# A change to a kernel

A Trainium2 kernel in raw Bass. Each change is traced through the code before it is run; then its result is given, and at the end why.

## The inputs

From the reference program:

~~~python
D_MODEL = 1024
BATCH = 1
SEQ = 1024
DEPTH = 1
DEC_BATCH = 8
DEC_SEQ = 4
PAST_LEN = 1024
PAGE_SIZE = 128
NSA_HEADS = 8
NSA_GROUPS = 2
NSA_HPG = NSA_HEADS // NSA_GROUPS
HEAD_DIM = 64
CMP_STRIDE = 16
CMP_LEN = 2 * CMP_STRIDE
CMP_HID = HEAD_DIM
SLC_BLOCK = 64
N_SEL = 16
WINDOW = 512
Q_BLOCK = 128
GLA_HEADS = 4
GLA_DK = 64
GLA_DV = 128
GLA_GATE_RANK = 16
GLA_TAU = 16.0
GLA_CHUNK = 64
D_FF = -(-8 * D_MODEL // (3 * 256)) * 256
EPS = 1e-6
NSA_Q = NSA_HEADS * HEAD_DIM
NSA_KV = 2 * NSA_GROUPS * HEAD_DIM
NSA_GATE = 3 * NSA_HEADS
GLA_QK = GLA_HEADS * GLA_DK
GLA_V = GLA_HEADS * GLA_DV
SPLIT_SIZES = (NSA_Q, NSA_KV, NSA_KV, NSA_KV, NSA_GATE, GLA_QK, GLA_QK, GLA_V, GLA_GATE_RANK, GLA_V, 2 * D_MODEL)
SPLIT_POINTS = tuple(int(s) for s in np.cumsum(SPLIT_SIZES)[:-1])
D_IN = sum(SPLIT_SIZES)
kernel_name = 'hybrid_nsa_gla_adaln_decoder_step'
~~~

The reference program's inputs, by name, type and shape:

~~~text
x_prompt: float32 [1, 1024, 1024]
x_sample: float32 [8, 4, 1024]
cache_cmp_kv: float32 [1, 80, 128, 2, 2, 64]
cache_slc_kv: float32 [1, 80, 128, 2, 2, 64]
state_win_kv: float32 [1, 8, 512, 2, 2, 64]
state_gla: float32 [1, 8, 4, 64, 128]
page_table: int32 [8, 8]
c_prompt: float32 [1, 1024]
c_sample: float32 [8, 1024]
w_ada: float32 [1, 1024, 6144]
b_ada: float32 [1, 6144]
g_pre_mix: float32 [1, 1024]
g_post_mix: float32 [1, 1024]
w_in: float32 [1, 1024, 4904]
cmp_w1_k: float32 [1, 2048, 64]
cmp_b1_k: float32 [1, 64]
cmp_w2_k: float32 [1, 64, 64]
cmp_pe_k: float32 [1, 32, 64]
cmp_w1_v: float32 [1, 2048, 64]
cmp_b1_v: float32 [1, 64]
cmp_w2_v: float32 [1, 64, 64]
cmp_pe_v: float32 [1, 32, 64]
w_gla_a2: float32 [1, 16, 256]
b_gla_a: float32 [1, 256]
gla_norm_g: float32 [1, 128]
w_nsa_o: float32 [1, 512, 1024]
w_gla_o: float32 [1, 512, 1024]
w_out: float32 [1, 1024, 1024]
g_pre_ffn: float32 [1, 1024]
g_post_ffn: float32 [1, 1024]
w_ff_gate: float32 [1, 1024, 2816]
w_ff_up: float32 [1, 1024, 2816]
w_ff_down: float32 [1, 2816, 1024]
~~~

## The kernel

This version passes the check below. Parts that the changes do not touch are left out, as marked.

~~~python
from contextlib import ExitStack
import numpy as np
import concourse.bacc as bacc
import concourse.bass as bass
from concourse import mybir
from concourse.bass_utils import run_bass_kernel_spmd
F32 = mybir.dt.float32
I32 = mybir.dt.int32
ALU = mybir.AluOpType
ACT = mybir.ActivationFunctionType
X = mybir.AxisListType.X
P = 128
D = 1024
KD = D // P
SEQ = 1024
QT = SEQ // P
NB = 8
DS = 4
ST = NB * DS
T = SEQ + ST
TT = QT + 1
NW = T // 3
NN = 3
PAST = 1024
PAGE = 128
NPAGE = PAST // PAGE
WIN = 512
HD = 64
HP = 4
GD = 2 * HD
GDK = 64
GDV = 128
GH = 4
# ... lines 34 to 37 left out
NCOND = 1 + NB
EPS = 1e-6
# ... lines 40 to 57 left out
Z_Q, Z_KC, Z_KS, Z_KW, Z_QG, Z_KG, Z_VC, Z_VS, Z_VW, Z_VG, ZU = 0, 4, 5, 6, 7, 9, 11, 12, 13, 14, 18
Z_TAIL = Z_VS
SH1, SC1, GA1, SH2, SC2, GA2 = (8 * i for i in range(6))
V_BADA, V_GPRE, V_GPOST, V_GPRE2, V_GPOST2, V_GNORM, V_B1K, V_B1V, V_N = 0, 48, 56, 64, 72, 80, 81, 82, 83
# ... lines 62 to 66 left out
def allocate(nc, ctx):
# ... lines 68 to 71 left out
    def sem(name):
        return nc.alloc_semaphore(name)
    m.sb, m.sem = sb, sem
    m.ps = ctx.enter_context(nc.psum_tensor("ps", [P, 8, 512], F32))
    m.ring = sb("ring", [P, SLOTS, KD, P])
# ... lines 77 to 80 left out
    m.big = sb("big", [P, at[5]])
    m.zT = m.big[:, 0:at[1]].rearrange("p (u t) -> p u t", t=T)
# ... lines 83 to 91 left out
    m.vecT = sb("vecT", [P, V_N])
    m.peT = sb("peT", [P, 64])
    m.ident = sb("ident", [P, P])
# ... lines 95 to 100 left out
    m.w2 = sb("compress_w2", [P, 2, P])
    m.cbias = sb("compress_bias", [P, 2])
# ... lines 103 to 105 left out
    m.cvt = held[0:64, 576:576 + (1 + NB) * GD].rearrange("p (b n) -> p b n", n=GD)
    z = m.zT[:, :, :].rearrange("p a b -> p (a b)")
    m.tail = z[:, Z_TAIL * T:ZU * T]
    m.vgf = m.vg[:, :, :, :].rearrange("p i h v -> p (i h v)")
    m.midw = z[:, Z_QG * T:Z_VC * T]
    m.w_in = [sem(f"weights_in_slot{i}") for i in range(SLOTS)]
    m.w_used = sem("weight_units_used")
    m.loads = [0] * SLOTS
    m.used = 0
    return m
def w_block(w, col, rows=D, n=P):
    return w.rearrange("(k p) n -> p k n", p=P)[:, :rows // P, col:col + n]
def dyn_block(w, unit):
    return w.rearrange("(k p) n -> p k n", p=P)[:, :, bass.ds(unit * P, P)]
def product(pe, out, w, rhs, first=True, last=True):
    nk = w.shape[1]
# ... lines 122 to 130 stand in the diff
def load_ada_unit(e, m, I, unit, slot, done):
    e.dma_start(m.ring[:, slot], dyn_block(I["w_ada"][0], unit)).then_inc(done, 16)
def modulation(m, dve, sums, a, b, step):
    def col(v, n=8):
        return m.vecT[:, v:v + n].unsqueeze(2).to_broadcast([P, n, NCOND])
    dve.tensor_tensor(m.modT[:, a:b, :], sums.rearrange("p (u c) -> p u c", c=NCOND),
# ... lines 137 to 147 left out
def load_first_layer(sp, w, to, g, done):
    r = slice(64 * g, 64 * g + 64)
    sp.dma_start(to[r, :, r], w[0].rearrange("(t d) h -> d t h", d=HD)).then_inc(done, 16)
def gelu_act(act, sums, x, u, bias, r, cmp_mm, g_act, g_dve):
    act.wait_ge(cmp_mm, r + 1)
    act.activation(x, sums, ACT.Identity, bias=bias).then_inc(g_act, 1)
    act.wait_ge(g_dve, 4 * r + 3 if isinstance(r, int) else r * 4 + 3)
    act.activation(u, u, ACT.Tanh, scale=0.7978845608028654).then_inc(g_act, 1)
def gelu_dve(dve, x, u, h, r, g_act, g_dve):
    dve.wait_ge(g_act, r * 2 + 1)
    dve.tensor_tensor(u, x, x, ALU.mult).then_inc(g_dve, 1)
    dve.wait_ge(g_dve, r * 4 + 1)
    dve.tensor_scalar(u, u, 0.044715, 1.0, ALU.mult, ALU.add).then_inc(g_dve, 1)
    dve.wait_ge(g_dve, r * 4 + 2)
    dve.tensor_tensor(u, u, x, ALU.mult).then_inc(g_dve, 1)
    dve.wait_ge(g_act, r * 2 + 2)
    dve.scalar_tensor_tensor(out=h, in0=u, scalar=1.0, in1=x, op0=ALU.add, op1=ALU.mult).then_inc(g_dve, 1)
def stage_prepare(m, I, O):
    nc, ps = m.nc, m.ps
    xs = m.zT[:, 0:9, 0:D]
    rows = m.work[:, 0:P]
    pes = m.work[0:64, P:2 * P]
    cr = m.work[0:NCOND, 1024:2048]
    junk = m.work[:, 2400:2400 + D]
# ... lines 172 to 193 stand in the diff
        @block.sync
        def _(sp):
            sp.dma_start(m.pt[:, :], I["page_table"].rearrange("b j -> (b j)").unsqueeze(0)).then_inc(pt_in, 16)
            for r0, a, n in ((V_BADA, I["b_ada"], 48), (V_GPRE, I["g_pre_mix"], 8), (V_GPOST, I["g_post_mix"], 8),
                             (V_GPRE2, I["g_pre_ffn"], 8), (V_GPOST2, I["g_post_ffn"], 8)):
                sp.dma_start(rows[r0:r0 + n, :], a.rearrange("o (a b) -> (o a) b", b=P)).then_inc(vec_in, 16)
            sp.dma_start(rows[V_GNORM:V_GNORM + 1, :], I["gla_norm_g"]).then_inc(vec_in, 16)
            for half in range(2):
                c = slice(half * HD, (half + 1) * HD)
                sp.dma_start(rows[V_B1K:V_B1K + 1, c], I["cmp_b1_k"]).then_inc(vec_in, 16)
                sp.dma_start(rows[V_B1V:V_B1V + 1, c], I["cmp_b1_v"]).then_inc(vec_in, 16)
                sp.dma_start(pes[0:32, c], I["cmp_pe_k"][0]).then_inc(vec_in, 16)
# ... lines 206 to 237 stand in the diff
            pool.memset(m.ident[:, :], 0.0).then_inc(id0, 1)
            pool.wait_ge(id0, 1)
            pool.affine_select(out=m.ident[:, :], in_=m.ident[:, :], compare_op=ALU.not_equal, fill=1.0, base=0,
# ... lines 241 to 243 left out
            for kv in range(2):
                for w in (w1[kv], m.w2[:, kv:kv + 1, :]):
                    for g in range(2):
                        if n >= 2:
                            pool.wait_ge(w_set, n - 1)
                        pool.memset(w[64 * g:64 * g + 64, :, 64 - 64 * g:128 - 64 * g], 0.0).then_inc(w_set, 1)
                        n += 1
        @block.tensor
        def _(pe):
            pe.wait_ge(id0, 2)
            pe.wait_ge(vec_in, 16 * 14)
            pe.transpose(ps[:, 6, 0:V_N], rows[0:V_N, :], m.ident[0:V_N, 0:V_N])
            pe.transpose(ps[:, 6, 128:192], pes, m.ident[0:64, 0:64])
            pe.wait_ge(c_in, 32)
            for k in range(KD):
                ins = pe.transpose(ps[:, 6, 256 + 16 * k:256 + 16 * k + NCOND], cr[:, k * P:(k + 1) * P],
                                   m.ident[0:NCOND, 0:NCOND])
            ins.then_inc(rows_T, 1)
# ... lines 262 to 311 stand in the diff
            ins.then_inc(xT_done, 1)
        @block.scalar
# ... lines 314 to 348 stand in the diff
                    act.wait_ge(xT_done, g + 1)
                    act.activation(m.hT[:, j, half * 512:(half + 1) * 512], ps[:, g % 4, :], ACT.Identity,
                                   bias=m.modT[:, SH1 + j, 0:1], scale=m.modT[:, SC1 + j, 0:1]).then_inc(ev_act, 1)
        @block.vector
        def _(dve):
            dve.memset(ss, 1.0).then_inc(ms_done, 1)
            dve.wait_ge(rows_T, 1)
            dve.tensor_copy(m.vecT[:, :], ps[:, 6, 0:V_N]).then_inc(rows_out, 1)
            dve.tensor_copy(m.peT[:, :], ps[:, 6, 128:192]).then_inc(rows_out, 1)
# ... lines 358 to 396 stand in the diff
                if g % 2 == 1:
                    dve.wait_ge(xT_done, g + 1)
                    dve.tensor_scalar(m.hT[:, j, half * 512:(half + 1) * 512], ps[:, g % 4, :],
# ... lines 400 to 402 left out
            hs = m.hT[:, :, SEQ:T].rearrange("p j (b s) -> p j b s", s=DS)
            pss = ps[:, 4, 0:KD * ST].rearrange("p (j b s) -> p j b s", b=NB, s=DS)
            dve.tensor_tensor(hs, pss, per_batch(m, SC1), ALU.mult).then_inc(mod_step, 1)
# ... lines 406 to 412 stand in the diff
    for g in range(2):
        sp.dma_start(m.ring[:, slot, :, g * HD:(g + 1) * HD],
                     w_block(I["w_in"][0], C_Q + (4 * g + u) * HD, n=HD)).then_inc(m.w_in[slot], 16)
def stage_project(m, I, O):
    nc, ps = m.nc, m.ps
# ... lines 418 to 426 left out
    w_in = I["w_in"][0]
# ... lines 428 to 431 left out
    def stores(i):
        n = P if i < QT else ST
        def rows(name, half):
            if i < QT:
                a = O[name + "_p"][0, 0].rearrange("t a g d -> t (a g d)")
                first = i * P if name != "win" else i * P - (SEQ - WIN)
                return a[first:first + P, half * GD:(half + 1) * GD]
            a = O[name + "_s"][0].rearrange("b t a g d -> b t (a g d)")
            return a[:, WIN - DS:WIN, half * GD:(half + 1) * GD] if name == "win" else a[:, :, half * GD:(half + 1) * GD]
# ... lines 441 to 446 left out
    with nc.Block() as block:
        @block.sync
        def _(sp):
            sp.wait_ge(narrow_pad, 1)
            sp.dma_start(narrow[:, :, 0:RANK], w_block(w_in, C_AG, n=RANK)).then_inc(narrow_in, 16)
            sp.dma_start(narrow[:, :, 32:56], w_block(w_in, C_GN, n=24)).then_inc(narrow_in, 16)
            for u in range(2, ZU):
                sp.wait_ge(m.w_used, u0 + u - 1)
                if u < QU:
                    load_query_unit(sp, m, I, u, u % 2)
                else:
                    sp.dma_start(m.ring[:, u % 2], w_block(w_in, cols[u - QU])).then_inc(m.w_in[u % 2], 16)
            for i in range(TT):
                sp.wait_ge(rows_act, i + 1)
                sp.wait_ge(rows_dve, 2 * i + 2)
                for to, src in stores(i):
                    sp.dma_start(to, src).then_inc(rows_out[i % 2], 16)
# ... lines 464 to 474 left out
        def _(pe):
# ... lines 476 to 483 left out
            with pe.Fori(0, QU // 2) as it:
                for s in range(2):
                    pe.wait_ge(m.w_in[s], it * 32 + 16 * (l0[s] + 2))
                    unit(it, s).then_inc(m.w_used, 1)
            with pe.Fori(0, ZO // 2) as it:
                for s in range(2):
                    pe.wait_ge(m.w_in[s], it * 16 + 16 * (l0[s] + QU + 1))
# ... lines 491 to 568 left out
    m.loads = [l0[0] + QU + ZO // 2, l0[1] + QU + ZO // 2] + l0[2:]
def keep(pool, done, ap, pattern, base, mult):
    ins = pool.affine_select(out=ap, in_=ap, compare_op=ALU.is_ge, fill=0.0, base=base, pattern=pattern,
                             channel_multiplier=mult)
    return ins
def stage_gla(m, I, O):
    nc, ps = m.nc, m.ps
    tail = m.zT[:, Z_TAIL:ZU, :].rearrange("p a b -> p (a b)")
    ogf = m.oglaT[:, :, :].rearrange("p a b -> p (a b)")
    W = m.work
# ... lines 579 to 581 left out
    S = tail[:, 0:17 * GDV].rearrange("p (c v) -> p c v", v=GDV)
# ... lines 583 to 597 left out
    ss, ms, rec, rstd = (W[:, 64 * i:64 * i + TT * GH] for i in range(4))
# ... lines 599 to 616 left out
    with nc.Block() as block:
# ... lines 618 to 635 left out
        def _(pool):
# ... lines 637 to 651 left out
            first = [(tri.rearrange("p (c t) -> p c t", c=2), [[64, 2], [1, 64]], 0, -1),
# ... lines 653 to 679 left out
        def _(pe):
# ... lines 681 to 695 left out
            for p in range(2):
# ... lines 697 to 717 left out
                def sums(i):
                    for hh in range(2):
                        r = slice(64 * hh, 64 * hh + 64)
                        bank = 4 + 2 * (i % 2) + hh
                        v = m.vg[:, i, 2 * p + hh, :]
                        for a in range(2):
                            pe.matmul(ps[:, bank, 0:P], am[:, i % 2, (2 * hh + a) * P:(2 * hh + a + 1) * P], v, start=a == 0, stop=False)
                        for c in range(2):
                            ins = pe.matmul(ps[64 * c:64 * c + 64, bank, 0:P],
                                            q[r, i * P + 64 * c:i * P + 64 * c + 64], S[r, 2 * i + c, :], start=False, stop=True)
                    ins.then_inc(o_mm, 1)
# ... lines 729 to 773 left out
        def _(act):
# ... lines 775 to 785 left out
            for p in range(2):
                half = lambda a, h: a[:, 0:SEQ].rearrange("p (c h t) -> p c h t", h=2, t=32)[:, :, h, :]
# ... lines 788 to 824 left out
        def _(dve):
# ... lines 826 to 845 left out
            for p in range(2):
# ... lines 847 to 864 left out
                half = lambda a, h: a[:, 0:SEQ].rearrange("p (c h t) -> p c h t", h=2, t=32)[:, :, h, :]
# ... lines 866 to 919 left out
                dve.tensor_tensor(S0, S0, decay[:, 16:24].unsqueeze(2).to_broadcast([P, NB, GDV]), ALU.mult).then_inc(smp, 1)
# ... lines 921 to 930 left out
            dve.wait_ge(nrm, TT)
            dve.tensor_scalar(ms, ss, 1.0 / GDV, EPS, ALU.mult, ALU.add).then_inc(nrm, 1)
            dve.wait_ge(nrm, TT + 1)
            dve.reciprocal(rec, ms).then_inc(nrm, 1)
            dve.wait_ge(sq, TT + 1)
# ... lines 936 to 940 left out
def stage_compress(m, I, O):
    nc, ps = m.nc, m.ps
    w1 = [first_layer_in_ring(m), m.tail[:, 0:4096].rearrange("p (t h) -> p t h", h=P)]
    kt = [m.work[:, 1024 * i:1024 * (i + 1)].rearrange("p (t n) -> p t n", t=CS) for i in range(2)]
    x, u, h = ([m.midw[:, 128 * i + 64 * kv:128 * i + 64 * kv + 63] for kv in range(2)] for i in range(3))
    w_set, w_ok = m.sem("prompt_block_diagonal_zeroed"), m.sem("prompt_value_weights_in")
    kt_done, cmp_mm = m.sem("prompt_tokens_laid_out"), m.sem("prompt_compress_sums")
    g_act, g_dve, out_mm = m.sem("prompt_gelu_by_act"), m.sem("prompt_gelu_by_dve"), m.sem("prompt_compressed_products")
    with nc.Block() as block:
        @block.sync
        def _(sp):
            sp.wait_ge(w_set, 2)
# ... lines 953 to 955 left out
        def _(pool):
            for g in range(2):
                pool.memset(w1[1][64 * g:64 * g + 64, :, 64 - 64 * g:128 - 64 * g], 0.0).then_inc(w_set, 1)
        @block.tensor
        def _(pe):
            for kv in range(2):
                if kv:
                    pe.wait_ge(w_ok, 32)
                pe.wait_ge(kt_done, 2)
# ... lines 965 to 967 left out
                ins.then_inc(cmp_mm, 1)
            for kv in range(2):
                pe.wait_ge(g_dve, 4 * kv + 4)
# ... lines 971 to 974 left out
                ins.then_inc(out_mm, 1)
        @block.scalar
        def _(act):
            act.activation(kt[1].rearrange("p t n -> p n t"),
                           m.zT[:, Z_VC, 0:SEQ].rearrange("p (n t) -> p n t", t=CS), ACT.Copy).then_inc(kt_done, 1)
            for kv in range(2):
                gelu_act(act, ps[:, kv, 0:63], x[kv], u[kv], m.cbias[:, kv:kv + 1], kv, cmp_mm, g_act, g_dve)
        @block.vector
        def _(dve):
            dve.wait_ge(kt_done, 1)
            dve.tensor_copy(kt[0].rearrange("p t n -> p n t"),
                            m.zT[:, Z_KC, 0:SEQ].rearrange("p (n t) -> p n t", t=CS)).then_inc(kt_done, 1)
            for kv in range(2):
                gelu_dve(dve, x[kv], u[kv], h[kv], kv, g_act, g_dve)
                dve.wait_ge(out_mm, kv + 1)
# ... lines 990 to 993 left out
def stage_samples(m, I, O):
    nc, ps = m.nc, m.ps
    W, tail = m.work, m.tail
# ... lines 997 to 1009 stand in the diff
    HS, blk = W[:, 1792:1920], W[:, 1920:2048]
    newm = W[:, 2048:2112].rearrange("p (q t) -> p q t", q=NQ)
    winm = W[:, 2112:2116]
# ... lines 1013 to 1018 left out
    hp = W[:, 2600:2666]
    imp, t14, drop = W[:, 2670:2684], W[:, 2690:2704], W[:, 2710:2726]
# ... lines 1021 to 1028 stand in the diff
    k_mm, s_mm, s_ok, ex, r_ok, i_mm = (m.sem("key_tiles_scored"), m.sem("scores_summed"), m.sem("scores_masked"),
                                        m.sem("probabilities_ready"), m.sem("normalised_compressed"),
                                        m.sem("importance_summed"))
    pT, pt_act, pt_dve, pv, on_ok, oT, gated = (m.sem("probabilities_turned"), m.sem("turned_by_act"),
                                                m.sem("turned_by_dve"), m.sem("values_summed"), m.sem("outputs_scaled"),
                                                m.sem("outputs_turned"), m.sem("outputs_gated"))
    seq = [(q, br) for q in range(NQ) for br in range(3)]
    win = I["state_win_kv"][0].rearrange("b (j p) a g d -> p b j (a g d)", p=P)
    KJ = [0, NPAGE, WIN // P]
    ada_used, mod_step = m.sem("modulation_units_used"), m.sem("rest_of_modulation_steps")
    ada_in = [m.sem(f"modulation_unit_in_slot{s}") for s in range(4)]
    mod = ps[:, 7, 0:LATER * NCOND]
    ADA = [4, [2, 3, 3], [1, 1, 1], [1, 1, 1]]
# ... lines 1042 to 1068 stand in the diff
                load_ada_unit(pool, m, I, EARLY + s, s, ada_in[s])
            pool.memset(sel, 0.0).then_inc(c_pool, 1)
            pool.memset(Qf, 0.0).then_inc(c_pool, 1)
# ... lines 1072 to 1078 left out
            pool.affine_select(out=sel, in_=sel, compare_op=ALU.not_equal, fill=1.0, base=0,
                               pattern=[[-8, 3], [-1, HP], [-HP, 2], [0, HD]], channel_multiplier=1).then_inc(c_pool, 1)
# ... lines 1081 to 1089 left out
        def _(pe):
            units = iter(range(LATER))
            def ada(n):
                for _ in range(n):
                    j = next(units)
                    pe.wait_ge(ada_in[j % 4], 16 * (j // 4 + 1))
                    product(pe, mod[:, j * NCOND:(j + 1) * NCOND], m.ring[:, j % 4], lambda k: m.cT[:, k, :]).then_inc(
# ... lines 1097 to 1099 left out
            for k in range(3):
                for h in range(HP):
                    c = (k * HP + h) * ST
                    ins = pe.matmul(ps[:, 0, c:c + ST], sel[:, k, h].rearrange("p g d -> p (g d)"), m.gnT[:, :],
                                    start=True, stop=True)
            ins.then_inc(gates_mm, 1)
# ... lines 1106 to 1115 stand in the diff
                qcols = lambda b: Qf[:, (BQ * q + b) * RB:(BQ * q + b + 1) * RB]
                if br == 0:
                    for b in range(BQ):
                        ins = pe.matmul(ps[rows(b), 0, 0:63], qcols(b), m.ckT[:, 1 + BQ * q + b, 0:63], start=True, stop=True)
                    ins.then_inc(s_mm, 1)
                else:
                    turn_keys(q, br, 0)
                    for b in range(BQ):
                        n = kn(q, br, b)
                        if b + 1 < BQ:
                            turn_keys(q, br, b + 1)
                        pe.wait_ge(kt_act, n + 1)
                        if br == 1:
                            pe.wait_ge(kt_dve, BQ * q + b + 1)
                        for c in range(KJ[br] // 4):
# ... lines 1131 to 1135 left out
                    pe.matmul(ps[:, 2, 0:ST], Qf[:, q * P:(q + 1) * P], m.zT[:, Z_KS + br - 1, SEQ:T], start=True,
# ... lines 1137 to 1145 left out
                for j in range(max(KJ[br], 1)):
                    ins = pe.transpose(ps[0:w, 5 + j // 4, (j % 4) * P:(j % 4 + 1) * P], S[:, j * P:j * P + w], m.ident[:, :])
                if br:
                    ins = pe.transpose(ps[0:ST, 2, P:2 * P], S[:, KJ[br] * P:KJ[br] * P + ST], m.ident[:, :])
                ins.then_inc(pT, 1)
# ... lines 1151 to 1165 stand in the diff
                pe.wait_ge(on_ok, r + 1)
                pe.transpose(ps[:, 2, 2 * P:3 * P], on, m.ident[:, :]).then_inc(oT, 1)
        @block.scalar
        def _(act):
            for r, (q, br) in enumerate(seq):
                if br:
                    for b in range(BQ):
                        n = kn(q, br, b)
                        act.wait_ge(kT, n + 1)
                        if n >= 2:
                            act.wait_ge(k_mm, n - 1)
                        act.activation(KT[n % 2][:, 0:512], ps[:, 3 + 2 * (n % 2), :], ACT.Copy).then_inc(kt_act, 1)
                act.wait_ge(s_ok, r + 1)
                L = 63 if br == 0 else KJ[br] * P + ST
                act.activation(S[:, 0:L], ps[:, 0, 0:63] if br == 0 else S[:, 0:L], ACT.Exp, bias=nmx,
                               accum_out=den).then_inc(ex, 1)
                act.wait_ge(pT, r + 1)
                if br == 0:
                    act.activation(PT[0:63, 0, :], ps[0:63, 5, 0:P], ACT.Copy).then_inc(pt_act, 1)
                else:
                    act.activation(PT[:, 0:4, :], ps[:, 5, :].rearrange("p (j r) -> p j r", j=4), ACT.Copy).then_inc(pt_act, 1)
        @block.vector
        def _(dve):
# ... lines 1189 to 1215 left out
            dve.tensor_copy(gateB, ps[:, 0, 0:384].rearrange("p (k h t) -> p k h t", k=3, h=HP)).then_inc(const_ok, 1)
            for r, (q, br) in enumerate(seq):
                L = 63 if br == 0 else KJ[br] * P + ST
                if br == 1:
                    for b in range(BQ):
                        n = kn(q, br, b)
                        dve.wait_ge(kT, n + 1)
                        if n >= 2:
                            dve.wait_ge(k_mm, n - 1)
                        dve.tensor_copy(KT[n % 2][:, 512:1024], ps[:, 4 + 2 * (n % 2), :]).then_inc(kt_dve, 1)
# ... lines 1226 to 1228 left out
                else:
# ... lines 1230 to 1238 left out
                    dve.tensor_reduce(nmx, S[:, 0:L], X, ALU.max, negate=True).then_inc(s_ok, 1)
# ... lines 1240 to 1278 left out
def stage_attention(m, I, O):
    nc, ps = m.nc, m.ps
    W, tail, vgf = m.work, m.tail, m.vgf
# ... lines 1282 to 1284 left out
    PT = [vgf[:, 2048 + 512 * i:2560 + 512 * i].rearrange("p (j q) -> p j q", j=4) for i in range(4)]
# ... lines 1286 to 1302 left out
    pT, pt, pv = m.sem("piece_turned"), m.sem("piece_copied"), m.sem("piece_summed")
# ... lines 1304 to 1309 left out
    before = lambda w: w - 2 if w >= 2 else -1
    with nc.Block() as block:
# ... lines 1312 to 1329 left out
        def _(pe):
# ... lines 1331 to 1352 left out
            def turn(it, w, a):
                p = p0[w] + a
                piece(pe, pt, it, before(p))
                if a == 0:
                    item(pe, ex, it, w)
                if w == 0:
                    for j in range(4):
                        ins = pe.transpose(ps[:, 4 + p % 2, j * P:(j + 1) * P], Pb[0][:, (4 * a + j) * P:(4 * a + j + 1) * P],
                                           m.ident[:, :])
                else:
                    for j in range(min(4, len(keys[w]) - 4 * a)):
                        ins = pe.transpose(ps[:, 4 + p % 2, j * P:(j + 1) * P],
                                           Pb[w % 2][:, (4 * a + j) * P:(4 * a + j + 1) * P], m.ident[:, :])
                ins.then_inc(pT, 1)
# ... lines 1367 to 1395 left out
            for n in range(2 * HP):
                h, half = n // 2, n % 2
# ... lines 1398 to 1404 left out
        def _(act):
# ... lines 1406 to 1411 left out
            def exps(it, w):
# ... lines 1413 to 1422 left out
                else:
                    n = len(keys[w]) * P
                    act.activation(Pb[w % 2][:, 0:n],
                                   ps[:, 2 * (w % 2):2 * (w % 2) + 2, :].rearrange("p a b -> p (a b)")[:, 0:n], ACT.Exp,
                                   bias=nmx[w % 2], accum_out=den[w % 4]).then_inc(ex, 1)
# ... lines 1428 to 1435 left out
            with act.Fori(0, HP) as it:
                item(act, qk, it, -1)
                for g in range(2):
                    r = slice(64 * g, 64 * g + 64)
                    act.activation(Qs[r, g:g + 1, :], m.zT[r, bass.ds(it, 1), 0:SEQ], ACT.Copy,
                                   scale=HD ** -0.5).then_inc(qs_ok, 1)
# ... lines 1442 to 1522 left out
def stage_merge(m, I, O):
    nc, ps = m.nc, m.ps
    W = m.work
# ... lines 1526 to 1530 left out
    step_mm, sig, mul, bank, add = (m.sem("merge_step_summed"), m.sem("merge_sigmoids"), m.sem("merge_products"),
                                    m.sem("merge_banks_free"), m.sem("merged_written"))
    w_in, w_n, w_g = I["w_in"][0], I["w_nsa_o"][0], I["w_gla_o"][0]
# ... lines 1534 to 1658 left out
    m.loads = [l0[s] + (s < GH) + (3 if s % 3 == 2 else 1) * KD // 2 for s in range(SLOTS)]
def stage_mix(m, I, O):
    nc, ps = m.nc, m.ps
# ... lines 1662 to 1669 left out
    xs = m.vg[0:ST].rearrange("p i h v -> p (i h v)")[:, 0:D]
# ... lines 1671 to 1674 left out
    groups = [(h, k) for h in range(2) for k in range(KD)]
    G = len(groups)
    with nc.Block() as block:
# ... lines 1678 to 1771 left out
        def _(dve):
# ... lines 1773 to 1777 left out
            def rstd():
# ... lines 1779 to 1827 left out
    m.loads = [l0[s] + (KD // 2 if s < 2 else 0) for s in range(SLOTS)]
def stage_ffn_up(m, I, O):
    nc, ps = m.nc, m.ps
# ... lines 1831 to 1890 left out
    m.loads = [l0[s] + (IT if s >= 2 else 0) for s in range(SLOTS)]
# ... lines 1892 to 1896 left out
def stage_ffn_down(m, I, O):
    nc, ps = m.nc, m.ps
# ... lines 1899 to 1902 left out
    rows = [m.guT[:, 0:2, :].rearrange("p u t -> p (u t)")[:, D * i:D * (i + 1)] for i in range(2)]
# ... lines 1904 to 1908 left out
    groups = [(h, k) for h in range(2) for k in range(KD)]
# ... lines 1910 to 2035 left out
def build(nc, I, O, probe=None, upto=len(STAGES)):
# ... lines 2037 to 2046 left out
    arrays, I, O = {}, {}, {}
# ... lines 2048 to 2050 left out
        I[name] = nc.dram_tensor("in_" + name, a.shape, mybir.dt.from_np(a.dtype), kind="ExternalInput").ap()
# ... lines 2052 to 2056 left out
~~~

## The check

Each version is built for the chip and then run in the instruction-level simulator with its race detector on. The run must end, and the outputs must be finite and agree with the reference within bounds. A version can fail by a data race, a semaphore race, a deadlock, NaN or inf, wrong values, a read of memory that it has not written, or a refusal by the build. The simulator fills memory that was never written with NaN and refuses most reads of bytes that still belong to an earlier tile. The race detector takes semaphore waits and drains, with what follows from them, as order. Queue order serves between TensorE's matmuls and transposes, except in the row-tile case below; on another engine it does not order a compute instruction's write after an earlier compute instruction's read, whatever the distance. It also counts as data races, when nothing orders them, two engines on one PSUM bank and 32-partition quadrant, reads included; two matmuls from different row tiles of one tiling mode into one bank and quadrant; and two Pool instructions in which different Q7 cores both read or both write the same 16 partitions, the cores being counted from each operand's start partition. A wait on an engine's compute instruction covers its earlier compute instructions. Most reads of SBUF or PSUM bytes last written under another tensor's name are refused, padding included.

## Change 1, to the kernel above

~~~diff
--- before.py
+++ after.py
@@ -122,9 +122,9 @@
     for k in range(nk):
         ins = pe.matmul(out, w[:, k, :], rhs(k), start=first and k == 0, stop=last and k == nk - 1)
     return ins
-def load_page(sp, m, I, cache, batch, j, half, out, done):
+def load_page(sp, m, I, cache, batch, j, out, done):
     page = sp.value_load(m.pt[0:1, bass.ds(batch * NPAGE + j, 1)], min_val=0, max_val=m.n_pool - 1)
-    src = I[cache][0].rearrange("n t a g d -> n t (a g d)")[bass.ds(page, 1), :, half * GD:(half + 1) * GD]
+    src = I[cache][0].rearrange("n t a g d -> n t (a g d)")[bass.ds(page, 1)]
     sp.dma_start(out, src.rearrange("o t c -> t (o c)")).then_inc(done, 16)
 EARLY = 16
 LATER = 48 - EARLY
@@ -172,22 +172,23 @@
     ss, ms, rec, rstd = (m.work[:, 3432 + 16 * i:3432 + 16 * i + TT] for i in range(4))
     og = m.oglaT[:, :, :].rearrange("p a b -> p (a b)")
     w1 = [a[:, 0:4096].rearrange("p (t h) -> p t h", h=P) for a in (m.vgf, m.tail)]
-    pages = [m.tail[:, 4096 + 1024 * b:5120 + 1024 * b].rearrange("p (j c) -> p j c", c=GD) for b in range(2)]
+    pages = [a.rearrange("p (j c) -> p j c", c=2 * GD) for a in
+             (m.tail[:, 4096:6144], m.midw[:, 9 * T - Z_QG * T:9 * T - Z_QG * T + 2048])]
     kt = og[:, 0:2048].rearrange("p (t b n) -> p t b n", t=CS, b=2)
     x, u, h = (og[:, 2048 + P * i:2048 + P * i + 2 * 63].rearrange("p (b n) -> p b n", b=2) for i in range(3))
     vec_in, c_in, x_in = m.sem("vectors_in"), m.sem("conditions_in"), m.sem("x_in")
     id0, rows_T, rows_out = m.sem("ident_ready"), m.sem("rows_transposed"), m.sem("row_columns_ready")
     mod_step = m.sem("modulation_steps")
     sq_done, ms_done, sqrt_done, xn_done = (m.sem("squares_done"), m.sem("mean_square_steps"), m.sem("rstd_ready"),
-                                            m.sem("x_scaled"))
+                                            [m.sem("even_x_scaled"), m.sem("odd_x_scaled")])
     xT_done, ev_act, ev_dve = m.sem("x_tiles_transposed"), m.sem("h_written_by_act"), m.sem("h_written_by_dve")
     w_set, w_ok = m.sem("block_diagonals_zeroed"), m.sem("compress_weights_in")
     pt_in, pages_in = m.sem("page_table_in"), [m.sem(f"past_pages_in{b}") for b in range(2)]
-    page_free = [m.sem(f"page_buffer_free{b}") for b in range(2)]
+    turned = [m.sem(f"pages_turned{b}") for b in range(2)]
     kt_done, cmp_mm, bias_mm, bias_done = (m.sem("tokens_laid_out"), m.sem("compress_sums"), m.sem("bias_sums"),
                                            m.sem("bias_ready"))
     g_act, g_dve, out_mm = m.sem("gelu_by_act"), m.sem("gelu_by_dve"), m.sem("compressed_products")
-    groups = [(j, h) for j in range(KD) for h in range(2)]
+    groups = [(j, h) for h in range(2) for j in range(KD)]
     NP = NB // 2
     assert 2 * 2 * NP == EARLY
     with nc.Block() as block:
@@ -206,32 +207,27 @@
                 sp.dma_start(pes[32:64, c], I["cmp_pe_v"][0]).then_inc(vec_in, 16)
             sp.dma_start(cr[0:1, :], I["c_prompt"]).then_inc(c_in, 16)
             sp.dma_start(cr[1:NCOND, :], I["c_sample"]).then_inc(c_in, 16)
-            sp.wait_ge(w_set, 4)
-            for g in range(2):
-                load_first_layer(sp, I["cmp_w1_k"], w1[0], g, w_ok)
-                sp.dma_start(m.w2[64 * g:64 * g + 64, 0, 64 * g:64 * g + 64], I["cmp_w2_k"][0]).then_inc(w_ok, 16)
+            for kv, (wa, wb) in enumerate((("cmp_w1_k", "cmp_w2_k"), ("cmp_w1_v", "cmp_w2_v"))):
+                sp.wait_ge(w_set, 4 * kv + 4)
+                for g in range(2):
+                    load_first_layer(sp, I[wa], w1[kv], g, w_ok)
+                    sp.dma_start(m.w2[64 * g:64 * g + 64, kv, 64 * g:64 * g + 64], I[wb][0]).then_inc(w_ok, 16)
             sp.wait_ge(pt_in, 16)
-            def round_(kv, it, first):
+            def pair(it, first):
                 for b in range(2):
                     if not first:
-                        sp.wait_ge(page_free[b], it + NP * kv)
+                        sp.wait_ge(turned[b], it * 2)
                     for j in range(NPAGE):
-                        load_page(sp, m, I, "cache_cmp_kv", it * 2 + b, j, kv, pages[b][:, j, :], pages_in[b])
-                for s in range(2):
+                        load_page(sp, m, I, "cache_cmp_kv", it * 2 + b, j, pages[b][:, j, :], pages_in[b])
+                for s in range(4):
                     if not first:
-                        sp.wait_ge(m.w_used, it * 2 + (2 * NP * kv + s - 1))
-                    load_ada_unit(sp, m, I, it * 2 + (2 * NP * kv + s), s, m.w_in[s])
-            round_(0, 0, True)
+                        sp.wait_ge(m.w_used, it * 4 + (s - 3))
+                    load_ada_unit(sp, m, I, it * 4 + s, s, m.w_in[s])
+            pair(0, True)
             with sp.Fori(1, NP) as it:
-                round_(0, it, False)
-            sp.wait_ge(w_set, 8)
-            for g in range(2):
-                load_first_layer(sp, I["cmp_w1_v"], w1[1], g, w_ok)
-                sp.dma_start(m.w2[64 * g:64 * g + 64, 1, 64 * g:64 * g + 64], I["cmp_w2_v"][0]).then_inc(w_ok, 16)
-            with sp.Fori(0, NP) as it:
-                round_(1, it, False)
+                pair(it, False)
             for s in range(2):
-                sp.wait_ge(m.w_used, EARLY - 2 + s + 1)
+                sp.wait_ge(m.w_used, EARLY - 4 + s + 1)
                 load_query_unit(sp, m, I, s, s)
         @block.gpsimd
         def _(pool):
@@ -262,50 +258,59 @@
             pe.wait_ge(rows_out, 3)
             def turn(kv, it):
                 for b in range(2):
-                    pe.wait_ge(pages_in[b], it * 128 + 128 * (NP * kv + 1))
+                    if kv == 0:
+                        pe.wait_ge(pages_in[b], it * 128 + 128)
                     for j in range(NPAGE):
-                        ins = pe.transpose(ps[:, 2 * b + j // 4, (j % 4) * P:(j % 4 + 1) * P], pages[b][:, j, :],
-                                           m.ident[:, :])
-                    ins.then_inc(page_free[b], 1)
-                for s in range(2):
-                    pe.wait_ge(m.w_in[s], it * 16 + 16 * (NP * kv + 1))
-                    product(pe, ps[:, 7, bass.ds((it * 2 + (2 * NP * kv + s)) * NCOND, NCOND)], m.ring[:, s],
+                        ins = pe.transpose(ps[:, 2 * b + j // 4, (j % 4) * P:(j % 4 + 1) * P],
+                                           pages[b][:, j, kv * GD:(kv + 1) * GD], m.ident[:, :])
+                    ins.then_inc(turned[b], 1)
+                for s in range(2 * kv, 2 * kv + 2):
+                    pe.wait_ge(m.w_in[s], it * 16 + 16)
+                    product(pe, ps[:, 7, bass.ds((it * 4 + s) * NCOND, NCOND)], m.ring[:, s],
                             lambda k: m.cT[:, k, :]).then_inc(m.w_used, 1)
             def sums(kv, it):
-                pe.wait_ge(kt_done, it * 4 + 4 * (NP * kv + 1))
+                pe.wait_ge(kt_done, it * 8 + 4 * (kv + 1))
                 for t in range(CL):
                     ins = pe.matmul(ps[:, 4, 0:2 * 63], w1[kv][:, t, :], kt[:, t % CS, :, t // CS:t // CS + 63],
                                     start=t == 0, stop=t == CL - 1)
                 ins.then_inc(cmp_mm, 1)
             def outs(kv, it):
-                pe.wait_ge(g_dve, it * 4 + 4 * (NP * kv + 1))
+                pe.wait_ge(g_dve, it * 8 + 4 * (kv + 1))
                 if kv == 0:
                     ins = pe.matmul(ps[:, 5, 0:2 * 63], m.w2[:, 0, :], h, start=True, stop=True)
                 else:
                     for b in range(2):
                         ins = pe.matmul(ps[0:63, 5, b * P:(b + 1) * P], h[:, b, :], m.w2[:, 1, :], start=True, stop=True)
                 ins.then_inc(out_mm, 1)
+            pe.wait_ge(w_ok, 128)
             for kv in range(2):
-                pe.wait_ge(w_ok, 64 * kv + 64)
                 for t in range(CL):
                     ins = pe.matmul(ps[:, 6, 400 + kv:401 + kv], w1[kv][:, t, :], m.peT[:, 32 * kv + t:32 * kv + t + 1],
                                     start=t == 0, stop=t == CL - 1)
-                ins.then_inc(bias_mm, 1)
-                turn(kv, 0)
-                sums(kv, 0)
-                with pe.Fori(1, NP) as it:
-                    turn(kv, it)
-                    outs(kv, it - 1)
-                    sums(kv, it)
-                outs(kv, NP - 1)
-            pe.wait_ge(xn_done, TT)
+            ins.then_inc(bias_mm, 1)
+            turn(0, 0)
+            sums(0, 0)
+            turn(1, 0)
+            outs(0, 0)
+            sums(1, 0)
+            with pe.Fori(1, NP) as it:
+                turn(0, it)
+                outs(1, it - 1)
+                sums(0, it)
+                turn(1, it)
+                outs(0, it)
+                sums(1, it)
+            outs(1, NP - 1)
             for g, (j, half) in enumerate(groups):
                 if g >= 4:
                     pe.wait_ge(ev_act if g % 2 == 0 else ev_dve, (g - 4) // 2 + 1)
+                for e in range(2):
+                    pe.wait_ge(xn_done[e], 2 * half + 2)
                 for i in range(4):
                     ins = pe.transpose(ps[:, g % 4, i * P:(i + 1) * P], xs[:, 4 * half + i, j * P:(j + 1) * P],
                                        m.ident[:, :])
                 ins.then_inc(xT_done, 1)
+            pe.wait_ge(xn_done[0], 5)
             for j in range(KD):
                 ins = pe.transpose(ps[:, 4, j * ST:(j + 1) * ST], xs[0:ST, QT, j * P:(j + 1) * P],
                                    m.ident[0:ST, 0:ST])
@@ -314,35 +319,33 @@
         def _(act):
             act.dma_start(xs[:, 0:QT, :], I["x_prompt"][0].rearrange("(i p) d -> p i d", p=P)).then_inc(x_in, 16)
             act.dma_start(xs[0:ST, QT, :], I["x_sample"].rearrange("b s d -> (b s) d")).then_inc(x_in, 16)
+            def square(i, n):
+                act.wait_ge(sq_done, i if isinstance(i, int) else i + 0)
+                act.activation(junk[0:n, :].unsqueeze(1), xs[0:n, bass.ds(i, 1), :], ACT.Square,
+                               accum_out=ss[0:n, bass.ds(i, 1)]).then_inc(sq_done, 1)
             def round_(kv, it):
                 for b in range(2):
-                    act.wait_ge(page_free[b], it + (NP * kv + 1))
+                    act.wait_ge(turned[b], it * 2 + (kv + 1))
                     act.activation(kt[:, :, b, 0:32].rearrange("p t n -> p n t"),
                                    ps[:, 2 * b, :].rearrange("p (n t) -> p n t", t=CS), ACT.Copy).then_inc(kt_done, 1)
+                square(it * 2 + (kv + 1), P)
                 gelu_act(act, ps[:, 4, 0:2 * 63].rearrange("p (b n) -> p b n", b=2), x, u, m.cbias[:, kv:kv + 1],
-                         it + NP * kv, cmp_mm, g_act, g_dve)
-            act.wait_ge(bias_done, 1)
-            round_(0, 0)
-            with act.Fori(1, NP) as it:
-                round_(0, it)
+                         it * 2 + kv, cmp_mm, g_act, g_dve)
             act.wait_ge(x_in, 32)
             act.wait_ge(ms_done, 1)
-            for i in range(TT):
-                n = P if i < QT else ST
-                if i:
-                    act.wait_ge(sq_done, i)
-                act.activation(junk[0:n, :], xs[0:n, i, :], ACT.Square, accum_out=ss[0:n, i:i + 1]).then_inc(
-                    sq_done, 1)
+            act.activation(junk, xs[:, 0, :], ACT.Square, accum_out=ss[:, 0:1]).then_inc(sq_done, 1)
+            act.wait_ge(bias_done, 2)
+            with act.Fori(0, NP - 1) as it:
+                round_(0, it)
+                round_(1, it)
+            for kv in range(2):
+                round_(kv, NP - 1)
             act.wait_ge(ms_done, 3)
             act.activation(rstd, rec, ACT.Sqrt).then_inc(sqrt_done, 1)
             act.wait_ge(sqrt_done, 1)
-            for i in range(TT):
+            for i in range(0, TT, 2):
                 n = P if i < QT else ST
-                act.activation(xs[0:n, i, :], xs[0:n, i, :], ACT.Copy, scale=rstd[0:n, i:i + 1]).then_inc(xn_done, 1)
-            act.wait_ge(bias_done, 2)
-            round_(1, 0)
-            with act.Fori(1, NP) as it:
-                round_(1, it)
+                act.activation(xs[0:n, i, :], xs[0:n, i, :], ACT.Copy, scale=rstd[0:n, i:i + 1]).then_inc(xn_done[0], 1)
             act.wait_ge(mod_step, 2)
             for g, (j, half) in enumerate(groups):
                 if g % 2 == 0:
@@ -358,39 +361,40 @@
             dve.tensor_copy(m.cT[:, :, :],
                             ps[:, 6, 256:384].rearrange("p (k c) -> p k c", c=16)[:, :, 0:NCOND]).then_inc(rows_out, 1)
             dve.wait_ge(rows_out, 3)
-            def bias(kv):
-                dve.wait_ge(bias_mm, kv + 1)
-                dve.tensor_tensor(m.cbias[:, kv:kv + 1], ps[:, 6, 400 + kv:401 + kv],
-                                  m.vecT[:, V_B1K + kv:V_B1K + kv + 1], ALU.add).then_inc(bias_done, 1)
+            dve.wait_ge(bias_mm, 1)
+            dve.tensor_tensor(m.cbias[:, :], ps[:, 6, 400:402], m.vecT[:, V_B1K:V_B1K + 2], ALU.add).then_inc(bias_done, 2)
             def lay_out(kv, it):
                 for b in range(2):
-                    dve.wait_ge(page_free[b], it + (NP * kv + 1))
+                    dve.wait_ge(turned[b], it * 2 + (kv + 1))
                     dve.tensor_copy(kt[:, :, b, 32:64].rearrange("p t n -> p n t"),
                                     ps[:, 2 * b + 1, :].rearrange("p (n t) -> p n t", t=CS)).then_inc(kt_done, 1)
             def write(kv, it):
-                dve.wait_ge(out_mm, it + (NP * kv + 1))
+                dve.wait_ge(out_mm, it * 2 + (kv + 1))
                 if kv == 0:
                     dve.tensor_scalar(m.ckT[:, bass.ds(it * 2 + 1, 2), 0:63],
                                       ps[:, 5, 0:2 * 63].rearrange("p (b n) -> p b n", b=2), 0.5, None, ALU.mult)
                 else:
                     dve.tensor_scalar(m.cvt[0:63, bass.ds(it * 2 + 1, 2), :],
                                       ps[0:63, 5, 0:2 * P].rearrange("p (b n) -> p b n", b=2), 0.5, None, ALU.mult)
-            def gelu(kv, it):
-                gelu_dve(dve, x, u, h, it + NP * kv, g_act, g_dve)
-            for kv in range(2):
-                bias(kv)
-                lay_out(kv, 0)
-                gelu(kv, 0)
-                with dve.Fori(1, NP) as it:
-                    lay_out(kv, it)
-                    write(kv, it - 1)
-                    gelu(kv, it)
-                write(kv, NP - 1)
-                if kv == 0:
-                    dve.wait_ge(sq_done, TT)
-                    dve.tensor_scalar(ms, ss, 1.0 / D, EPS, ALU.mult, ALU.add).then_inc(ms_done, 1)
-                    dve.wait_ge(ms_done, 2)
-                    dve.reciprocal(rec, ms).then_inc(ms_done, 1)
+            def pair(it, first):
+                lay_out(0, it)
+                if not first:
+                    write(1, it - 1)
+                gelu_dve(dve, x, u, h, it * 2, g_act, g_dve)
+                lay_out(1, it)
+                write(0, it)
+                gelu_dve(dve, x, u, h, it * 2 + 1, g_act, g_dve)
+            pair(0, True)
+            with dve.Fori(1, NP) as it:
+                pair(it, False)
+            dve.wait_ge(sq_done, TT)
+            dve.tensor_scalar(ms, ss, 1.0 / D, EPS, ALU.mult, ALU.add).then_inc(ms_done, 1)
+            dve.wait_ge(ms_done, 2)
+            dve.reciprocal(rec, ms).then_inc(ms_done, 1)
+            write(1, NP - 1)
+            dve.wait_ge(sqrt_done, 1)
+            for i in range(1, TT, 2):
+                dve.tensor_scalar(xs[:, i, :], xs[:, i, :], rstd[:, i:i + 1], None, ALU.mult).then_inc(xn_done[1], 1)
             dve.wait_ge(m.w_used, EARLY)
             modulation(m, dve, ps[:, 7, 0:EARLY * NCOND], 0, EARLY, mod_step)
             for g, (j, half) in enumerate(groups):
@@ -406,7 +410,7 @@
             dve.wait_ge(mod_step, 3)
             dve.tensor_tensor(hs, hs, per_batch(m, SH1), ALU.add)
     m.used += EARLY
-    m.loads = [EARLY // 2] * 2 + [0] * 4
+    m.loads = [EARLY // 4] * 4 + [0] * 2
 def per_batch(m, sec):
     return m.modT[:, sec:sec + 8, 1:NCOND].unsqueeze(3).to_broadcast([P, 8, NB, DS])
 def load_query_unit(sp, m, I, u, slot):
@@ -997,13 +1001,14 @@
     RB = 2 * HP * DS
     BQ = P // RB
     NQ = NB // BQ
-    kpg = [tail[:, 1024 * i:1024 * (i + 1)].rearrange("p (j c) -> p j c", c=GD) for i in range(2)]
-    KT = [tail[:, 2048 + 1024 * i:3072 + 1024 * i] for i in range(2)]
-    S = tail[:, 4096:5152]
-    PT = tail[:, 5152:6304].rearrange("p (j r) -> p j r", r=P)
-    V = [None, m.vgf[:, 0:4096].rearrange("p (b j c) -> p b j c", b=BQ, c=GD),
-         m.midw[:, 0:2048].rearrange("p (b j c) -> p b j c", b=BQ, c=GD)]
-    gateB = m.midw[:, 2048:2432].rearrange("p (k h t) -> p k h t", k=3, h=HP)
+    kv = [a.rearrange("p (j c) -> p j c", c=2 * GD) for a in (m.vgf[:, 0:2048], m.vgf[:, 2048:4096],
+                                                             m.midw[:, 0:2048], m.midw[:, 2048:4096])]
+    gateB = m.vgf[:, 4096:4480].rearrange("p (k h t) -> p k h t", k=3, h=HP)
+    kw = [m.zT[:, Z_KC, 512 * i:512 * (i + 1)].rearrange("p (j c) -> p j c", c=GD) for i in range(2)]
+    KT = [tail[:, 1024 * i:1024 + 1024 * i] for i in range(2)]
+    S = tail[:, 2048:3104]
+    PT = tail[:, 3104:4256].rearrange("p (j r) -> p j r", r=P)
+    vw = tail[:, 4256:6304].rearrange("p (b j c) -> p b j c", b=BQ, c=GD)
     sel = W[0:24, 0:1536].rearrange("p (k h g d) -> p k h g d", k=3, h=HP, g=2)
     Qb = W[:, 1536:1792].rearrange("p (b g h t) -> p b g h t", b=NB, g=2, h=HP)
     Qf = W[:, 1536:1792]
@@ -1021,8 +1026,8 @@
     nmx, den, rden, mn, jd = (W[:, 2730 + i:2731 + i] for i in range(5))
     Pn = W[:, 2740:2804]
     NJ = NSLC - 2
-    k_in = [m.sem(f"key_pages_in{i}") for i in range(2)]
-    v_in = [None, m.sem("selected_values_in"), m.sem("window_values_in")]
+    kv_in = [m.sem(f"past_in_buffer{b}") for b in range(BQ)]
+    k_in, v_in = [m.sem(f"window_keys_in{i}") for i in range(2)], m.sem("window_values_in")
     c_pool, c_own = m.sem("sample_constants"), m.sem("sample_vector_chain")
     gates_mm, kT, kt_act, kt_dve = m.sem("gates_spread"), m.sem("keys_turned"), m.sem("keys_by_act"), m.sem("keys_by_dve")
     const_ok = m.sem("sample_masks_ready")
@@ -1042,27 +1047,23 @@
     assert ADA[0] + NQ * sum(map(sum, ADA[1:])) == LATER
     def kn(q, br, b):
         return q * 2 * BQ + (br - 1) * BQ + b
-    def k_total(n):
-        return sum(16 * (NPAGE if (j // BQ) % 2 == 0 else 1) for j in range(n % 2, n + 1, 2))
     with nc.Block() as block:
         @block.sync
         def _(sp):
-            for q, br in seq:
-                if br == 0:
-                    continue
-                if q:
-                    sp.wait_ge(pv, 3 * (q - 1) + br + 1)
+            for q in range(NQ):
                 for b in range(BQ):
-                    n = kn(q, br, b)
-                    if n >= 2:
-                        sp.wait_ge(kT, n - 1)
-                    if br == 1:
-                        for j in range(NPAGE):
-                            load_page(sp, m, I, "cache_slc_kv", BQ * q + b, j, 0, kpg[n % 2][:, j, :], k_in[n % 2])
-                            load_page(sp, m, I, "cache_slc_kv", BQ * q + b, j, 1, V[1][:, b, j, :], v_in[1])
-                    else:
-                        sp.dma_start(kpg[n % 2][:, 0:KJ[2], :], win[:, BQ * q + b, :, 0:GD]).then_inc(k_in[n % 2], 16)
-                        sp.dma_start(V[2][:, b], win[:, BQ * q + b, :, GD:2 * GD]).then_inc(v_in[2], 16)
+                    if q:
+                        sp.wait_ge(pv, 3 * (q - 1) + 2)
+                    for j in range(NPAGE):
+                        load_page(sp, m, I, "cache_slc_kv", BQ * q + b, j, kv[b][:, j, :], kv_in[b])
+                for b in range(BQ):
+                    n = BQ * q + b
+                    if b >= 2:
+                        sp.wait_ge(kT, kn(q, 2, b) - 1)
+                    if q:
+                        sp.wait_ge(pv, 3 * (q - 1) + 3)
+                    sp.dma_start(kw[b % 2], win[:, n, :, 0:GD]).then_inc(k_in[b % 2], 16)
+                    sp.dma_start(vw[:, b], win[:, n, :, GD:2 * GD]).then_inc(v_in, 16)
         @block.gpsimd
         def _(pool):
             for s in range(4):
@@ -1106,10 +1107,13 @@
             pe.wait_ge(const_ok, 1)
             def turn_keys(q, br, b):
                 n = kn(q, br, b)
-                pe.wait_ge(k_in[n % 2], k_total(n))
+                if br == 1:
+                    pe.wait_ge(kv_in[b], 16 * NPAGE * (q + 1))
+                else:
+                    pe.wait_ge(k_in[b % 2], 16 * (2 * q + b // 2 + 1))
                 for j in range(KJ[br]):
-                    ins = pe.transpose(ps[:, 3 + 2 * (n % 2) + j // 4, (j % 4) * P:(j % 4 + 1) * P], kpg[n % 2][:, j, :],
-                                       m.ident[:, :])
+                    ins = pe.transpose(ps[:, 3 + 2 * (n % 2) + j // 4, (j % 4) * P:(j % 4 + 1) * P],
+                                       kv[b][:, j, 0:GD] if br == 1 else kw[b % 2][:, j, :], m.ident[:, :])
                 ins.then_inc(kT, 1)
             for r, (q, br) in enumerate(seq):
                 rows = lambda b: slice(RB * b, RB * b + RB)
@@ -1151,15 +1155,15 @@
                 ada(ADA[2][br])
                 pe.wait_ge(pt_act, r + 1)
                 pe.wait_ge(pt_dve, r + 1)
-                if br:
-                    pe.wait_ge(v_in[br], (q + 1) * 16 * BQ * (NPAGE if br == 1 else 1))
+                if br == 2:
+                    pe.wait_ge(v_in, 16 * BQ * (q + 1))
                 for b in range(BQ):
                     out = ps[rows(b), 2, 0:GD]
                     if br == 0:
                         ins = pe.matmul(out, PT[0:63, 0, rows(b)], m.cvt[0:63, 1 + BQ * q + b, :], start=True, stop=True)
                     else:
                         for j in range(KJ[br]):
-                            pe.matmul(out, PT[:, j, rows(b)], V[br][:, b, j, :], start=j == 0, stop=False)
+                            pe.matmul(out, PT[:, j, rows(b)], kv[b][:, j, GD:2 * GD] if br == 1 else vw[:, b, j, :], start=j == 0, stop=False)
                         ins = pe.matmul(out, PT[0:ST, 8, rows(b)], m.vtm[0:ST, QT, br - 1, :], start=False, stop=True)
                 ins.then_inc(pv, 1)
                 ada(ADA[3][br])
~~~

### Trace

1. The hunks in order.
   - `load_page` loses `half` and loads all 256 columns of a page.
   - Prepare buffers: `pages` become 2048-column buffers in `m.tail[:, 4096:6144]` and in midw. `turned` replaces `page_free`, `xn_done` becomes a list, and `groups` is reordered.
   - Prepare SP: all first-layer loads come first, then `pair` over 4 ring slots.
   - Prepare PE: `turn`, `sums` and `outs` alternate kv inside one loop, with banks 0-3, 4, 5, 6, 7.
   - Prepare ACT: the `square` calls move into `round_`, and only even tiles are scaled.
   - Prepare DVE: one bias instruction, `pair`, and scaling of the odd tiles.
   - `m.loads` becomes `[4]*4+[0]*2`.
   - Samples: new `kv`, `kw`, `vw`, `gateB`, `KT`, `S` and `PT`; semaphores `kv_in`, `k_in`, `v_in`; SP loads, `turn_keys`, and the value matmuls.

2. Buffer bounds. T=1056. midw runs over units 7 to 10 and is 4224 wide; `pages[1]` takes 2112:4160, that is units 9 and 10. `xs = m.zT[:, 0:9, 0:D]` stops at unit 8, so they are apart. tail is 6*1056=6336 wide, `w1[1]` takes 0:4096 and `pages[0]` 4096:6144. No overlap.

3. Page reload. Does SP overwrite pages still to be turned? `sp.wait_ge(turned[b], it * 2)` at it=1 needs 2. PE increments `turned[b]` once for each kv, so both halves of trip 0 are turned. At it=3 it needs 6, three full trips. PE waits `it * 128 + 128` for eight 16-step DMAs per trip: 128 at it=0, 512 at it=3. The counts agree.

4. Ring slots. Unit `it*4+s` uses slot s. The reload wait is `it * 4 + (s - 3)`: it=1, s=0 gives 1, s=3 gives 4; it=3, s=3 gives 12. Each is the count after the slot's previous unit. The query loads wait on 13 and 14, the last units of slots 0 and 1. Each of slots 0-3 is loaded 4 times, as `[EARLY // 4] * 4` records, and stage_project forms its wait from `l0[s]`: 16*(4+2)=96 = 64 of units plus 32 of the split query load. How the left-out stages use slots 2 and 3 is not printed, apart from totals that start from `l0`.

5. PE order against kt and PSUM. turn(0,0) raises turned to 1; ACT and DVE lay out, kt_done=4; sums(0,0) waits 4. turn(1,0) then rewrites banks 0-3 after that wait, so the readers are done. ACT's next kt write waits turned=2, which covers sums(0,0) ahead of it on PE. sums(1,0) waits 8; trip 3 waits 28 and 32. The TensorE order is the one the check accepts.

6. Gelu chain. outs(0,it) waits g_dve 8it+4 and outs(1,it) 8it+8. DVE does `write(1, it - 1)` before the first gelu and `write(0, it)` before the second, so bank 5 is read before PE rewrites it, and h is rewritten only after out_mm shows its reader finished. PE runs outs before the next sums, so cmp_mm lets ACT rewrite x only after g_dve. No cycle appears: DVE's gelu 0 precedes its wait on turned=2, and PE reaches turn(1,0) without it.

7. Bias. Both column groups go to bank 6 one after the other; the second start clears bits and not data, as the Trainium skill's PSUM page says, and the first group is already complete. One DVE add of [P,2] raises bias_done by 2, which ACT awaits. `w_ok` is 8 DMAs of 16, namely 128.

8. Squares. ACT now runs `square(it * 2 + (kv + 1), P)`. First, i=0 outside the loop. In `act.Fori(0, NP - 1)`, it=0 gives i=1,2; it=1 gives 3,4; it=2 gives 5,6. Then `for kv in range(2): round_(kv, NP - 1)` gives i=7 and i=8. Each waits sq_done i, so junk is ordered, and the final count is 9=TT.
   Is n right at i=8? QT=8 is the sample tile. The removed code had `n = P if i < QT else ST`; the new call always passes P. So the last one reads `xs[0:128, 8, :]`.

9. Who writes `xs[32:128, 8, :]`? The loads are `xs[:, 0:QT, :]`, tiles 0 to 7, and `xs[0:ST, QT, :]`, rows 0 to 31 with ST=32. Pages start at unit 9, `w1[1]` at unit 12, and `rows`, `pes`, `cr` and `junk` lie in work. `dve.memset(ss, 1.0)` fills ss, not xs. Lines 241-243 are left out within the Pool code; the old code read no row beyond ST and needed no such fill. On the printed lines those 96 rows of unit 8 are unwritten in the first stage, so the Square reads never-written bytes.

10. What follows. The accumulator puts NaN in ss rows 32-127 of column 8, over the 1.0 of the memset; ms, rec and rstd carry it there. The scaling of tile 8 uses `rstd[0:ST]`, and DVE's odd tiles use columns 1,3,5,7, so the outputs would stay finite. The fault is thus the read itself and NaN on the way.

11. Scaling. `xn_done[0]` counts tiles 0,2,4,6,8 and `xn_done[1]` counts 1,3,5,7. PE waits 2 of each for half 0, 4 for half 1, then 5 for the sample tile. DVE's in-place writes follow sq_done=9, and `rstd` follows sqrt_done. In the new group order, g parity still matches the evacuating engine. Sound.

12. Samples, layout. RB=32, BQ=4, NQ=2. kv fills vgf 0:4096 and midw 0:4096; gateB ends at 4480 of 4608. In tail, KT ends at 2048, S at 3104, PT at 4256, vw at 6304 of 6336. kw takes 1024 columns of Z_KC, whose printed reader is in stage_compress; any later reader is not shown.

13. Samples, waits. For q=1, pages wait pv=2, after r=1, which covers the turns and value matmuls of q=0. Window b=2 at q=0 waits kT≥5, where n=4 on slot 0 has been turned; q=1 waits pv=3. `k_in` for q=0: b=0 gives 16, b=2 gives 32; for q=1, 48 and 64. `kv_in` is 128 then 256, `v_in` 64 then 128. All match, and SP holds no wait that PE cannot meet.

14. Weighing. The semaphore counts and orderings of both rewritten stages hold on the printed lines. The certain fault on every schedule is the 128-row Square of the 32-row sample tile in the first stage. It is met as a read of never-written memory, before any NaN could matter elsewhere. The forecast is a failure of that kind, with a NaN report as the near alternative.

Verdict before the run: it reads memory that it has not written, or goes out of bounds (chance of passing: 10 in 100).

### Result

The version read memory that it had not written, or went out of bounds.

~~~text
RuntimeError: Attempt to read data for sbuf tensor big (id: 8) accessed memory that's partially uninitialized
~~~

## Trying a fix

Steps 8 and 9 found this fault: tensor `big` holds `xs`, and the last `square(it * 2 + (kv + 1), P)` reads tile 8 beyond its ST rows. The repair must pass ST for that one call and keep P elsewhere; other printed tile-8 accesses already stop at ST.

~~~diff
--- before.py
+++ after.py
@@ -329,5 +329,5 @@
                     act.activation(kt[:, :, b, 0:32].rearrange("p t n -> p n t"),
                                    ps[:, 2 * b, :].rearrange("p (n t) -> p n t", t=CS), ACT.Copy).then_inc(kt_done, 1)
-                square(it * 2 + (kv + 1), P)
+                square(it * 2 + (kv + 1), ST if isinstance(it, int) and it * 2 + kv + 1 == QT else P)
                 gelu_act(act, ps[:, 4, 0:2 * 63].rearrange("p (b n) -> p b n", b=2), x, u, m.cbias[:, kv:kv + 1],
                          it * 2 + kv, cmp_mm, g_act, g_dve)
~~~

The two rounds after the loop have an integer `it` of 3, so only kv=1 reaches QT and gets 32 rows; loop trips and tile 7 keep 128. Rows 32 to 127 of column 8 in `ss` stay at the memset's 1.0. No count or wait moves. The remaining risk is a second fault, likely in left-out users of the samples buffers or slots 2 and 3; the printed waits support a pass. Chance of passing: 85 in 100.

The patched version passed the check.

The run confirms that the 32-row Square removes the refusal and that no second fault stops the simulator; the patched version was not run on a chip. The patch cures the fault: it adds no wait and gives up no part of the change. The forecast's risk about left-out users of the samples buffers and of slots 2 and 3 was a guess, and the check found nothing there.

## Why change 1 failed

The deciding rule is the checker's, stated in the check: a version can fail by a read of memory that it has not written, as this Square's read of `xs` does.

The kernel before the change protected the same Square with `n = P if i < QT else ST`, inside a Python loop whose `i` was always an integer.

By the code a chip's outputs would escape (not run): the stray sums stay in per-element steps, and tile 8 is scaled by `rstd[0:ST, 8:9]`.

The trace in hindsight. Steps 8 and 9 decided it. Step 10 followed the values and found that the outputs would stay finite, which agrees with the code.

Step 9 rested partly on left-out Pool lines, where a fill could have stood. The message and the patched version, which changes only the rows of one Square, settle that doubt. Step 4's slots 2 and 3 and step 12's later readers of Z_KC also rested on unprinted lines. The patched version keeps those parts unchanged and passes the check. The trace named no second fault.

To carry over. When per-tile work is moved into a shared loop body, check that the short last tile still gets its own row count, and compare each read's rows with the rows the load wrote.
